# A change to a kernel

A Trainium2 kernel in raw Bass. Each change is traced through the code before it is run; then its result is given, and at the end why.

## The inputs

From the reference program:

~~~python
D_MODEL = 1024
BATCH = 1
SEQ = 512
DEPTH = 1
POOL_WINDOWS = (2, 4, 8, 16)
POOL_WIDTH = D_MODEL // 2
POOL_GROUP = POOL_WIDTH // len(POOL_WINDOWS)
ATTN_WIDTH = D_MODEL - POOL_WIDTH
HEAD_DIM = 64
N_HEADS = ATTN_WIDTH // HEAD_DIM
IN_WIDTH = POOL_WIDTH + 3 * ATTN_WIDTH
MOBA_BLOCK = 256
MOBA_TOP_K = 3
QUERY_CHUNK = 32
NUM_BUCKETS = 32
MAX_DISTANCE = 128
D_FF = 4 * D_MODEL
EPS = 1e-6
kernel_name = "hymba_pool_moba_sandwich_block"
_drawn_inputs = setup_inputs
def setup_inputs(seed: int = 0) -> dict:
    key = jax.random.key(seed)
    ks = jax.random.split(key, 16)
    L = DEPTH
    nrm = lambda k, shape, sc: jax.random.normal(k, shape, jnp.float32) * sc
    gain = lambda k, shape: 1.0 + 0.05 * jax.random.normal(k, shape, jnp.float32)
    return {
        "x": jax.random.normal(ks[0], (BATCH, SEQ, D_MODEL), jnp.float32),
        "g_mix_pre": gain(ks[1], (L, D_MODEL)),
        "w_in": nrm(ks[2], (L, D_MODEL, IN_WIDTH), D_MODEL ** -0.5),
        "w_pool": nrm(ks[3], (L, len(POOL_WINDOWS), POOL_GROUP, POOL_GROUP), POOL_GROUP ** -0.5),
        "pool_scale": 1.0 + 0.1 * jax.random.normal(ks[4], (L, POOL_WIDTH), jnp.float32),
        "rel_bias": nrm(ks[5], (NUM_BUCKETS, N_HEADS), 0.5),
        "g_pool_out": gain(ks[6], (L, POOL_WIDTH)),
        "g_attn_out": gain(ks[7], (L, ATTN_WIDTH)),
        "w_out": nrm(ks[8], (L, D_MODEL, D_MODEL), D_MODEL ** -0.5),
        "g_mix_post": gain(ks[9], (L, D_MODEL)),
        "g_mlp_pre": gain(ks[10], (L, D_MODEL)),
        "w_up": nrm(ks[11], (L, D_MODEL, D_FF), D_MODEL ** -0.5),
        "w_down": nrm(ks[12], (L, D_FF, D_MODEL), D_FF ** -0.5),
        "g_mlp_post": gain(ks[13], (L, D_MODEL)),
    }
def setup_inputs(seed=0):
    import zlib
    import numpy as np
    out = dict(_drawn_inputs(seed))
    spreads = {}
    factors = {}
    for name, (base, spread) in spreads.items():
        noise = np.random.default_rng([zlib.crc32(name.encode()), seed]).standard_normal(out[name].shape)
        drawn = base * np.exp(spread * noise) if base else spread * noise
        out[name] = __import__('jax').numpy.asarray(drawn.astype(out[name].dtype))
    for name, factor in factors.items():
        out[name] = (out[name] * factor).astype(out[name].dtype)
    return out
~~~

## The kernel

This version passes the check below. Parts that the changes do not touch are left out, as marked.

~~~python
from contextlib import ExitStack
import concourse.bass as bass
from concourse import mybir
F32 = mybir.dt.float32
F16 = mybir.dt.float16
ALU = mybir.AluOpType
ACT = mybir.ActivationFunctionType
AX = mybir.AxisListType.X
ds = bass.ds
P = 128
SEQ, D = 512, 1024
NT = SEQ // P
KC = D // P
HALF = 512
POOL_W = D // 2
WINDOWS = (2, 4, 8, 16)
NG = len(WINDOWS)
PAD = max(WINDOWS)
HD = 64
NPAIR = POOL_W // P
STEPS = 2 * NT
D_FF = 4 * D
NF = D_FF // P
BUCKETS = 32
NEAR = 2 * P
SPAN = 3 * P
WS = 32.0
EPS = 1e-6
MASKED = -1e30
UNIT = 1024
RAW = 4
SLOT_V = 0
SLOT_Q, SLOT_K, SLOT_U = 4, 5, 6
U_ORDER = (3, 0, 1, 2)
SLOT_YA, SLOT_YP = 0, 4
SLOT_SQ = 2
SLOT_MIX = (7, 8, 10, 11)
D_WO, D_UP = 8, 12
ND = NF // 2
def loads_until(d):
    return sum(32 if 2 <= e < D_WO else 16 for e in range(d % RAW, d + 1, RAW))
def hybrid_layer(nc, x, w_in, w_pool, pool_scale, rel_bias, g_mix_pre, g_pool_out, g_attn_out,
                 w_out, g_mix_post, g_mlp_pre, w_up, w_down, g_mlp_post, bucket_rows, edge_table, out):
    ctx = ExitStack()
    with ctx:
        def sb(name, shape, dt=F32):
            return ctx.enter_context(nc.sbuf_tensor(name, shape, dt))
        def sem(name):
            return ctx.enter_context(nc.semaphore(name))
        x_tok = sb("x_tok", [P, NT, D])
        hT = sb("hT", [P, 2, KC, SEQ], F16)
        raw = sb("raw", [P, RAW, 2 * UNIT])
        big = sb("big", [P, 16, 2, UNIT], F16)
# ... lines 54 to 64 left out
        stat = sb("stat", [P, 112])
# ... lines 66 to 73 left out
        def by_tile(row):
            return row.rearrange("p (t n) -> p t n", n=P)
        def mix(t):
            return big[:, SLOT_MIX[t], :, :].rearrange("p a n -> p (a n)").bitcast(F32)
        def y_half(slot, c):
            return big[:, slot + c // 2, c % 2, :].rearrange("p (a n) -> p a n", a=2)
# ... lines 80 to 82 left out
        prob = [scr[:, 0:512], scr[:, 512:1024]]
        pT = [scr[:, 1024 + 512 * b:1536 + 512 * b].bitcast(F16).rearrange("p (a n) -> p a n", a=2) for b in range(2)]
        qT = scr[:, 2048:2560].bitcast(F16).rearrange("p (a n) -> p a n", a=2)
        kT = scr[:, 2560:3072].bitcast(F16).rearrange("p (a n) -> p a n", a=2)
        u_pad, win_a, win_b = (scr[:, 3072 + 528 * n:3600 + 528 * n] for n in range(3))
        y_tok = scr[:, 4656:5168].rearrange("p (t n) -> p t n", t=NT)
        junk1 = scr[:, 5168:5680]
        xs2 = [scr[:, 0:1024], scr[:, 1024:2048]]
        row_mix_post, row_mlp_pre, junk2, row_mlp_post = (scr[:, 2048 + 1024 * n:3072 + 1024 * n] for n in range(4))
        relu = [scr[:, 0:512], scr[:, 512:1024]]
        squared = [scr[:, 1024:1536], scr[:, 1536:2048]]
        y_out = [scr[:, 0:1024], scr[:, 1024:2048]]
        ss_x, r_x = stat[:, 0:4], stat[:, 4:8]
        neg_max, row_sum, row_inv = stat[:, 8:12], stat[:, 12:16], stat[:, 16:20]
        ss_attn = stat[:, 20:36]
        r_branches, r_pool, r_attn = stat[:, 36:44], stat[:, 36:40], stat[:, 40:44]
        ss_mix, r_mix, ss_x1, r_x1 = stat[:, 44:48], stat[:, 48:52], stat[:, 52:56], stat[:, 56:60]
        ss_ff, r_ff = stat[:, 60:68], stat[:, 68:72]
        ss_branches, ss_ff_sum = stat[:, 72:80], stat[:, 80:84]
        ss_attn_sum = stat[:, 84:88]
        shifted = stat[:, 88:112]
        bank = [ctx.enter_context(nc.psum_tensor(f"bank{i}", [P, HALF], F32)) for i in range(8)]
        S, PT, O, J = bank[0:2], bank[2:4], bank[4:6], bank[6:8]
        q_psum = J[1][:]
        q_reversed = bass.AP(q_psum.tensor, q_psum.offset + P - 1, [list(q_psum.ap[0]), [P, NT], [-1, P]])
        rows_dram = nc.dram_tensor("diag_rows_dram", (8, SPAN), F32, kind="Internal").ap()
        x_in = [sem(f"x_in{t}") for t in range(NT)]
        raw_in = [sem(f"raw_in{s}") for s in range(RAW)]
        const_in, pre_in, rows_out, bias_in, late_rows_in = (
            sem(n) for n in ("const_in", "pre_in", "rows_out", "bias_in", "late_rows_in"))
        y_stored = [sem(f"y_stored{t}") for t in range(NT)]
        pool_const, pool_step = sem("pool_const"), sem("pool_step")
        x_squared, rx_ready, xs_ready, xT_mm, hT_hi, hT_lo = (
            sem(n) for n in ("x_squared", "rx_ready", "xs_ready", "xT_mm", "hT_hi", "hT_lo"))
        vec_mm, vec_ready, diag_mm, diag_copied, wp_hi, wp_lo = (
            sem(n) for n in ("vec_mm", "vec_ready", "diag_mm", "diag_copied", "wp_hi", "wp_lo"))
        gain_mm, gain_ready = sem("gain_mm"), sem("gain_ready")
        split_hi, split_lo = sem("split_hi"), sem("split_lo")
        first_hi, first_lo = sem("first_hi"), sem("first_lo")
# ... lines 122 to 140 left out
        down_mm, ff_done, ff_squared, ff_ss, rf_ready, ff_scaled, y_ready = (
            sem(n) for n in ("down_mm", "ff_done", "ff_squared", "ff_ss", "rf_ready", "ff_scaled", "y_ready"))
        out_groups = [(br, t, h) for br, t in (("pool", 0), ("pool", 1), ("attn", 0), ("attn", 1), ("pool", 2),
                                               ("attn", 2), ("pool", 3), ("attn", 3)) for h in range(2)]
        def out_bank(br, t, h):
            i = out_groups.index((br, t, h))
            return J[i] if i < 2 else bank[(4, 5, 2, 3, 0, 1)[(i - 2) % 6]]
        block = ctx.enter_context(nc.Block())
        @block.sync
        def _(sp):
            for t in range(NT):
                sp.dma_start(x_tok[:, t, :], x[0, t * P:(t + 1) * P, :]).then_inc(x_in[t], 16)
            w_in_chunks = w_in[0].rearrange("(c p) n -> p c n", p=P)
            w_out_chunks = w_out[0].rearrange("(c p) n -> p c n", p=P)
            w_up_chunks = w_up[0].rearrange("(c p) n -> p c n", p=P)
            w_down_chunks = w_down[0].rearrange("(c p) n -> p c n", p=P)
            scale_rows = pool_scale.rearrange("a (g n) -> (a g) n", n=P)
            gain_rows = g_pool_out.rearrange("a (g n) -> (a g) n", n=P)
            def wait_raw_free(d):
                if d >= RAW:
                    sp.wait_ge(split_lo, d - RAW + 1)
            for d in range(2):
                sp.dma_start(raw[:, d, :].rearrange("p (c n) -> p c n", n=HALF),
                             w_in_chunks[:, 4 * d:4 * d + 4, 3 * POOL_W:4 * POOL_W]).then_inc(raw_in[d], 16)
            columns = []
            for n in range(NPAIR):
                columns += [POOL_W + n * P, 2 * POOL_W + n * P, U_ORDER[n] * P]
            for d in range(2, D_WO):
                if d == RAW:
                    for dst, src in ((rel_tab[0:BUCKETS, :], rel_bias),
                                     (onehot, bucket_rows),
                                     (vec_rows[0:1, :], scale_rows[NG - 1:NG, :]),
                                     (vec_rows[1:NG, :], scale_rows[0:NG - 1, :]),
                                     (vec_rows[NG:NG + 1, :], gain_rows[NG - 1:NG, :]),
                                     (vec_rows[NG + 1:2 * NG, :], gain_rows[0:NG - 1, :]),
                                     (vec_rows[2 * NG:3 * NG, :], g_attn_out.rearrange("a (g n) -> (a g) n", n=P)),
                                     (wp_raw[:, 0:P], w_pool[0, NG - 1]),
                                     (wp_raw[:, P:NG * P].rearrange("p (g n) -> p g n", n=P),
                                      w_pool[0, 0:NG - 1].rearrange("g c n -> c g n")),
                                     (edges[:], bass.AP(edge_table.tensor, edge_table.offset,
                                                        [[0, P], [1, NG * PAD + NG]]))):
                        sp.dma_start(dst, src).then_inc(const_in, 16)
                wait_raw_free(d)
                for e in range(2):
                    c0 = columns[2 * (d - 2) + e]
                    sp.dma_start(raw[:, d % RAW, e * UNIT:(e + 1) * UNIT].rearrange("p (c n) -> p c n", n=P),
                                 w_in_chunks[:, :, c0:c0 + P]).then_inc(raw_in[d % RAW], 16)
            for d in range(D_WO, D_UP):
                wait_raw_free(d)
                c0 = 2 * (d - D_WO)
                sp.dma_start(raw[:, d % RAW, :].rearrange("p (c n) -> p c n", n=D),
                             w_out_chunks[:, c0:c0 + 2, :]).then_inc(raw_in[d % RAW], 16)
            with sp.Fori(0, ND // RAW) as i:
                for s in range(RAW):
                    sp.wait_ge(split_lo, i * RAW + (D_UP + s - RAW + 1))
                    sp.dma_start(raw[:, s, :].rearrange("p (c n) -> p c n", n=2 * P),
                                 w_up_chunks[:, :, ds(i * (RAW * 2 * P) + s * 2 * P, 2 * P)]).then_inc(raw_in[s], 16)
            with sp.Fori(0, ND // RAW) as i:
                for s in range(RAW):
                    sp.wait_ge(split_lo, i * RAW + (D_UP + ND + s - RAW + 1))
                    sp.dma_start(raw[:, s, :].rearrange("p (c n) -> p c n", n=D),
                                 w_down_chunks[:, ds(i * (2 * RAW) + 2 * s, 2), :]).then_inc(raw_in[s], 16)
            for t in range(NT):
                for h in range(2):
                    cols = slice(h * HALF, (h + 1) * HALF)
                    sp.wait_ge(y_ready, 2 * t + h + 1)
                    sp.dma_start(out[0, t * P:(t + 1) * P, cols], y_out[t % 2][:, cols]).then_inc(y_stored[t], 16)
            for t in range(NT):
                sp.wait_ge(y_stored[t], 32)
        @block.gpsimd
        def _(pool):
            steps = [0]
            used = [0]
            def link(ins):
                steps[0] += 1
                ins.then_inc(pool_step, 1)
                pool.wait_ge(pool_step, steps[0])
            def diagonal(tile, base, step):
                link(nc.gpsimd.memset(tile[:], 0.0))
                link(nc.gpsimd.affine_select(out=tile[:], in_=tile[:], compare_op=ALU.not_equal, fill=1.0, base=base,
                                             pattern=[[step, P]], channel_multiplier=1))
# ... lines 222 to 227 left out
            pool.sem_inc(pool_const, 1)
            def rsqrt(dst, src, n, scale, eps):
                v = shifted[:, used[0]:used[0] + n]
                used[0] += n
                link(nc.gpsimd.tensor_scalar(v, src, scale, eps, ALU.mult, ALU.add))
                return nc.gpsimd.tensor_tensor(dst, v, nhalf[:, 0:n], ALU.pow)
            for t in range(NT):
                pool.wait_ge(x_squared, t + 1)
                rsqrt(r_x[:, t:t + 1], ss_x[:, t:t + 1], 1, 1.0 / D, EPS).then_inc(rx_ready, 1)
            pool.wait_ge(diag_copied, 1)
            pool.dma_start(rows_dram, diag_row).then_inc(rows_out, 16)
            pool.wait_ge(rows_out, 16)
            pool.dma_start(bias.rearrange("p (h n) -> p h n", n=NEAR),
                           bass.AP(rows_dram.tensor, 0, [[1, P], [SPAN, 8], [1, NEAR]])).then_inc(bias_in, 16)
            pool.wait_ge(wp_hi, 1)
            link(nc.gpsimd.tensor_scalar(wp_raw, wp_raw, WS, None, ALU.mult))
            nc.gpsimd.tensor_tensor(wp[:, NG * P:2 * NG * P], wp_raw, wp[:, 0:NG * P], ALU.subtract).then_inc(wp_lo, 1)
            def add_squares(n):
                total = sq_pool[:, 0:SEQ]
                return nc.gpsimd.tensor_tensor(total, total, sq_pool[:, n * SEQ:(n + 1) * SEQ], ALU.add)
            for n in range(NG):
                g = U_ORDER[n]
                w = WINDOWS[g]
                pool.wait_ge(u_copied, n + 1)
                if n == 0:
                    nc.gpsimd.memset(win_a[:, 0:PAD], 0.0)
                    link(nc.gpsimd.memset(win_b[:, 0:PAD], 0.0))
                    pool.wait_ge(const_in, 16 * 10)
                    pool.wait_ge(pad_ready, 1)
                else:
                    pool.wait_ge(mixed_ready, n)
                src, step = u_pad, 1
                dst, other = (win_a, win_b) if g % 2 == 0 else (win_b, win_a)
                while step < w:
                    link(nc.gpsimd.tensor_tensor(dst[:, PAD:], src[:, PAD:], src[:, PAD - step:PAD + SEQ - step],
                                                 ALU.add))
                    src, dst, other, step = dst, other, dst, 2 * step
                nc.gpsimd.tensor_tensor(src[:, PAD:2 * PAD], src[:, PAD:2 * PAD], edges[:, g * PAD:(g + 1) * PAD],
                                        ALU.mult).then_inc(window_ready, 1)
                if n >= 2:
                    pool.wait_ge(pm_sq, n)
                    link(add_squares(n - 1))
            pool.wait_ge(pm_sq, NG)
            add_squares(NG - 1).then_inc(squares_ready, 1)
            pool.wait_ge(branch_ss, 1)
            rsqrt(r_branches, ss_branches, 2 * NT, WS * WS / POOL_W, WS * WS * EPS).then_inc(branch_r_ready, 1)
            for t in range(NT):
                pool.wait_ge(mix_squared, t + 1)
                rsqrt(r_mix[:, t:t + 1], ss_mix[:, t:t + 1], 1, 1.0 / D, EPS).then_inc(rm_ready, 1)
                pool.wait_ge(x1_squared, t + 1)
                rsqrt(r_x1[:, t:t + 1], ss_x1[:, t:t + 1], 1, 1.0 / D, EPS).then_inc(r1_ready, 1)
            for t in range(NT):
                pool.wait_ge(ff_squared, 2 * (t + 1))
                link(nc.gpsimd.tensor_tensor(ss_ff_sum[:, t:t + 1], ss_ff[:, 2 * t:2 * t + 1],
                                             ss_ff[:, 2 * t + 1:2 * t + 2], ALU.add))
                rsqrt(r_ff[:, t:t + 1], ss_ff_sum[:, t:t + 1], 1, 1.0 / D, WS * WS * EPS).then_inc(rf_ready, 1)
        def pre_gain(c):
            return vecs[:, 5 * NG + c:5 * NG + c + 1]
        def split_dst(d, part):
            if d < D_WO:
                return big[:, 2 * d:2 * d + 2, part, :]
            if d < D_UP:
                return wo[:, 2 * (d - D_WO):2 * (d - D_WO) + 2, part, :]
            if d == D_UP + 2 * ND - 1:
                return wo[:, 0:2, part, :]
            r = 2 * (d % 2)
            return ring[:, r:r + 2, part, :]
        def raw_halves(d):
            return raw[:, d % RAW, :].rearrange("p (s n) -> p s n", s=2)
        def split_hi_op(act, d, i=0):
            act.wait_ge(raw_in[d % RAW], i * 16 + loads_until(d))
            nc.scalar.activation(split_dst(d, 0), raw_halves(d), ACT.Copy, scale=WS).then_inc(split_hi, 1)
        def split_lo_op(dve, d, i=0):
            dve.wait_ge(split_hi, i * RAW + (d + 1))
            nc.vector.scalar_tensor_tensor(out=split_dst(d, 1), in0=raw_halves(d), scalar=WS, in1=split_dst(d, 0),
                                           op0=ALU.mult, op1=ALU.subtract).then_inc(split_lo, 1)
        @block.scalar
        def _(act):
            act.dma_start(pre_rows, g_mix_pre.rearrange("a (c n) -> (a c) n", n=P)).then_inc(pre_in, 16)
            act.wait_ge(pool_const, 1)
            nc.scalar.activation(junk0[:, 0:1], ones[:], ACT.Square).then_inc(table_loaded, 1)
            act.wait_ge(table_loaded, 1)
            for t in range(NT):
                act.wait_ge(x_in[t], 16)
                if t >= 1:
                    act.wait_ge(x_squared, t)
                nc.scalar.activation(junk0, x_tok[:, t, :], ACT.Square,
                                     accum_out=ss_x[:, t:t + 1]).then_inc(x_squared, 1)
            def input_hi(chunks):
                for c in chunks:
                    act.wait_ge(xT_mm, c + 1)
                    nc.scalar.activation(hT[:, 0, c, :], bank[c][:], ACT.Copy, scale=pre_gain(c)).then_inc(hT_hi, 1)
            act.wait_ge(raw_in[0], 16)
            nc.scalar.activation(big[:, 0, 0, :], raw[:, 0, 0:UNIT], ACT.Copy, scale=WS).then_inc(first_hi, 1)
            input_hi(range(0, 4))
            nc.scalar.activation(big[:, 1, 0, :], raw[:, 0, UNIT:2 * UNIT], ACT.Copy, scale=WS).then_inc(split_hi, 1)
            input_hi(range(4, KC))
            for d in range(1, D_WO):
                split_hi_op(act, d)
            act.wait_ge(const_in, 16 * 10)
            nc.scalar.activation(wp[:, 0:NG * P], wp_raw, ACT.Copy,
                                 scale=WS).then_inc(wp_hi, 1)
            for t in range(NT):
                act.wait_ge(v_mm, t + 1)
                nc.scalar.activation(v_hi[:, t, :], bank[t][:], ACT.Copy, scale=1 / WS).then_inc(v_hi_done, 1)
            split_hi_op(act, D_WO)
            split_hi_op(act, D_WO + 1)
            def qk_parts(p):
                act.wait_ge(qk_proj, 2 * p + 2)
                nc.scalar.activation(kT[:, 0, :], J[0][:], ACT.Copy, scale=1 / WS).then_inc(qk_hi, 1)
                nc.scalar.activation(by_tile(qT[:, 0, :]), q_reversed, ACT.Copy, scale=1 / WS / 8).then_inc(qk_hi, 1)
            def exp_step(p, s):
                n = (s % NT + 1) * P
                act.wait_ge(max_ready, p * STEPS + (s + 1))
                if s >= 2:
                    act.wait_ge(pT_mm, p * STEPS + (s - 1))
                c = s % 4
                nc.scalar.activation(prob[s % 2][:, 0:n], S[s % 2][:, 0:n], ACT.Exp, bias=neg_max[:, c:c + 1],
                                     accum_out=row_sum[:, c:c + 1]).then_inc(exp_done, 1)
            def pool_branch_hi(p, src):
                act.wait_ge(pm_mm, p + 1)
                nc.scalar.activation(sq_pool[:, ds(p * SEQ, SEQ)], src[:], ACT.Square,
                                     scale=vecs[:, ds(p + 3 * NG, 1)]).then_inc(pm_sq, 1)
                nc.scalar.activation(flat[:, ds(p * UNIT + SLOT_YP * 2 * UNIT, SEQ)], src[:], ACT.Copy,
                                     scale=vecs[:, ds(p + 4 * NG, 1)]).then_inc(pm_hi, 1)
            def pair(p, last):
                exp_step(p, 0)
                act.wait_ge(u_mm, p + 1)
                nc.scalar.activation(u_pad[:, PAD:], O[0][:], ACT.Copy, scale=1 / WS).then_inc(u_copied, 1)
                for s in range(STEPS):
                    n = (s % NT + 1) * P
                    act.wait_ge(pT_mm, p * STEPS + (s + 1))
                    if s >= 2:
                        act.wait_ge(pv_mm, p * STEPS + (s - 1))
                    nc.scalar.activation(pT[s % 2][:, 0, 0:n], PT[s % 2][:, 0:n], ACT.Copy).then_inc(pT_hi, 1)
                    if s + 1 < STEPS:
                        exp_step(p, s + 1)
                    if s == 5:
                        act.wait_ge(pooled, p + 1)
                        nc.scalar.activation(flat[:, ds((p * 3 + SLOT_U) * (2 * UNIT), SEQ)], win_a[:, PAD:],
                                             ACT.Copy).then_inc(mixed_hi, 1)
                if last:
                    pool_branch_hi(p, S[0])
# ... lines 371 to 380 left out
                nc.scalar.activation(y_chunk, PT[0][:], ACT.Copy,
                                     scale=vecs[:, ds(p + 2 * NG, 1)]).then_inc(yT_hi, 1)
                if not last:
                    pool_branch_hi(p, O[1])
# ... lines 385 to 398 left out
            def pool_share(t):
                for h in range(2):
                    act.wait_ge(outp_mm, 2 * t + h + 1)
                    nc.scalar.activation(mix(t)[:, h * HALF:(h + 1) * HALF], out_bank("pool", t, h)[:], ACT.Copy,
                                         scale=r_pool[:, t:t + 1]).then_inc(outp_scaled, 1)
            def mix_square(t):
                act.wait_ge(mix_ready, 2 * (t + 1))
                if t >= 1:
                    act.wait_ge(x1_squared, t)
                nc.scalar.activation(junk2, mix(t), ACT.Square, accum_out=ss_mix[:, t:t + 1]).then_inc(mix_squared, 1)
            def x1_square(t):
                act.wait_ge(x1_ready, t + 1)
                act.wait_ge(mix_squared, t + 1)
                nc.scalar.activation(junk2, x_tok[:, t, :], ACT.Square,
                                     accum_out=ss_x1[:, t:t + 1]).then_inc(x1_squared, 1)
            def input2_hi(t):
                for h in range(2):
                    act.wait_ge(x1T_mm, 2 * t + h + 1)
                    nc.scalar.activation(hT[:, 0, 4 * h:4 * h + 4, t * P:(t + 1) * P],
                                         J[h][:].rearrange("p (c n) -> p c n", n=P), ACT.Copy).then_inc(h2_hi, 1)
            act.wait_ge(branch_r_ready, 1)
            pool_share(0)
# ... lines 421 to 435 left out
            with act.Fori(0, ND // RAW) as i:
                for dd in range(RAW):
                    for e in range(2):
                        j = 2 * dd + e
                        act.wait_ge(up_mm, i * (2 * RAW) + (j + 1))
                        if j >= 2:
                            act.wait_ge(sq_done, i * (2 * RAW) + (j - 1))
                        nc.scalar.activation(relu[j % 2], bank[j % 4][:], ACT.Relu, scale=1 / WS).then_inc(relu_done, 1)
                        act.wait_ge(relu_done, i * (2 * RAW) + (j + 1))
                        nc.scalar.activation(flat[:, ds(i * (2 * RAW * UNIT) + j * UNIT, SEQ)], relu[j % 2],
# ... lines 446 to 455 left out
            for t in range(NT):
                for h in range(2):
                    act.wait_ge(ff_done, 2 * t + h + 1)
                    if 2 * t + h:
                        act.wait_ge(ff_squared, 2 * t + h)
                    nc.scalar.activation(junk2[:, 0:HALF], bank[2 * t + h][:], ACT.Square,
                                         accum_out=ss_ff[:, 2 * t + h:2 * t + h + 1]).then_inc(ff_squared, 1)
        @block.vector
        def _(dve):
            dve.sem_inc(yT_lo, 1)
            dve.sem_inc(pm_lo, 1)
            dve.wait_ge(gain_mm, 1)
            nc.vector.tensor_copy(vecs[:, 5 * NG:5 * NG + KC], bank[7][:, 0:KC]).then_inc(gain_ready, 1)
            for t in range(NT):
                dve.wait_ge(rx_ready, t + 1)
                nc.vector.tensor_scalar(xs[t], x_tok[:, t, :], r_x[:, t:t + 1], None, ALU.mult).then_inc(xs_ready, 1)
            dve.wait_ge(gain_ready, 1)
            def input_lo(chunks):
                for c in chunks:
                    dve.wait_ge(hT_hi, c + 1)
                    nc.vector.scalar_tensor_tensor(out=hT[:, 1, c, :], in0=bank[c][:], scalar=pre_gain(c), in1=hT[:, 0, c, :],
                                                   op0=ALU.mult, op1=ALU.subtract).then_inc(hT_lo, 1)
            dve.wait_ge(first_hi, 1)
            nc.vector.scalar_tensor_tensor(out=big[:, 0, 1, :], in0=raw[:, 0, 0:UNIT], scalar=WS, in1=big[:, 0, 0, :],
                                           op0=ALU.mult, op1=ALU.subtract).then_inc(first_lo, 1)
            input_lo(range(0, 4))
            dve.wait_ge(split_hi, 1)
            nc.vector.scalar_tensor_tensor(out=big[:, 1, 1, :], in0=raw[:, 0, UNIT:2 * UNIT], scalar=WS,
                                           in1=big[:, 1, 0, :], op0=ALU.mult, op1=ALU.subtract).then_inc(split_lo, 1)
            input_lo(range(4, KC))
            split_lo_op(dve, 1)
            split_lo_op(dve, 2)
            dve.wait_ge(diag_mm, 1)
            nc.vector.tensor_copy(diag_row, bank[4][0:8, 0:SPAN]).then_inc(diag_copied, 1)
            dve.wait_ge(vec_mm, 1)
            nc.vector.tensor_copy(vecs[:, 0:3 * NG], bank[5][:, 0:3 * NG]).then_inc(vec_ready, 1)
            dve.wait_ge(vec_ready, 1)
            nc.vector.tensor_scalar(vecs[:, 3 * NG:4 * NG], vecs[:, 0:NG], 1 / WS, None, ALU.mult).then_inc(vec_ready, 1)
            dve.wait_ge(vec_ready, 2)
            nc.vector.tensor_tensor(vecs[:, 4 * NG:5 * NG], vecs[:, 3 * NG:4 * NG], vecs[:, NG:2 * NG],
                                    ALU.mult).then_inc(vec_ready, 1)
            nc.vector.memset(u_pad[:, 0:PAD], 0.0).then_inc(pad_ready, 1)
            for d in range(3, D_WO):
                split_lo_op(dve, d)
            for t in range(NT):
                dve.wait_ge(v_hi_done, t + 1)
                nc.vector.scalar_tensor_tensor(out=v_lo[:, t, :], in0=bank[t][:], scalar=1 / WS, in1=v_hi[:, t, :],
                                               op0=ALU.mult, op1=ALU.subtract).then_inc(v_lo_done, 1)
            for d in range(D_WO, D_WO + 2):
                split_lo_op(dve, d)
            def qk_parts(p):
                dve.wait_ge(qk_hi, 2 * p + 1)
                nc.vector.scalar_tensor_tensor(out=kT[:, 1, :], in0=J[0][:], scalar=1 / WS, in1=kT[:, 0, :],
                                               op0=ALU.mult, op1=ALU.subtract).then_inc(qk_lo, 1)
                dve.wait_ge(qk_hi, 2 * p + 2)
                nc.vector.scalar_tensor_tensor(out=by_tile(qT[:, 1, :]), in0=q_reversed, scalar=1 / WS / 8,
                                               in1=by_tile(qT[:, 0, :]), op0=ALU.mult,
                                               op1=ALU.subtract).then_inc(qk_lo, 1)
            def max_step(p, s):
                i, h, b = s % NT, s // NT, s % 2
                n = (i + 1) * P
                near = min(NEAR, n)
                dve.wait_ge(score_mm, p * STEPS + (s + 1))
                nc.vector.tensor_tensor(S[b][:, n - near:n], S[b][:, n - near:n],
                                        bias[:, ds(p * (2 * NEAR) + (h * NEAR + NEAR - near), near)],
                                        ALU.add).then_inc(biased, 1)
                dve.wait_ge(biased, p * STEPS + (s + 1))
                c = s % 4
                nc.vector.tensor_reduce(neg_max[:, c:c + 1], S[b][:, 0:n], AX, ALU.max,
                                        negate=True).then_inc(max_ready, 1)
            def norm_step(p, s):
                i, h = s % NT, s // NT
                c = s % 4
                dve.wait_ge(pv_mm, p * STEPS + (s + 1))
                dve.wait_ge(inv_ready, p * STEPS + (s + 1))
                nc.vector.tensor_scalar(y_tok[:, i, h * HD:(h + 1) * HD], O[s % 2][:, 0:HD], row_inv[:, c:c + 1],
                                        None, ALU.mult).then_inc(y_normed, 1)
            def pool_branch_lo(p, src):
                dve.wait_ge(pm_sq, p + 1)
                dve.wait_ge(pm_hi, p + 1)
                place = p * UNIT + SLOT_YP * 2 * UNIT
                nc.vector.scalar_tensor_tensor(out=flat[:, ds(place + SEQ, SEQ)], in0=src[:],
                                               scalar=vecs[:, ds(p + 4 * NG, 1)], in1=flat[:, ds(place, SEQ)],
                                               op0=ALU.mult, op1=ALU.subtract).then_inc(pm_lo, 1)
            def pair(p, last):
                max_step(p, 0)
                for s in range(STEPS):
# ... lines 543 to 549 left out
                    nc.vector.tensor_tensor(pT[s % 2][:, 1, 0:n], PT[s % 2][:, 0:n], pT[s % 2][:, 0, 0:n],
                                            ALU.subtract).then_inc(pT_lo, 1)
                    if s >= 1:
                        norm_step(p, s - 1)
                    if s == 4:
                        dve.wait_ge(window_ready, p + 1)
                        nc.vector.scalar_tensor_tensor(out=win_a[:, PAD:], in0=win_a[:, PAD:],
                                                       scalar=edges[:, ds(p + NG * PAD, 1)], in1=u_pad[:, PAD:],
                                                       op0=ALU.mult, op1=ALU.subtract).then_inc(pooled, 1)
                    if s == 6:
                        dve.wait_ge(mixed_hi, p + 1)
                        place = (p * 3 + SLOT_U) * (2 * UNIT)
                        nc.vector.tensor_tensor(flat[:, ds(place + SEQ, SEQ)], win_a[:, PAD:],
                                                flat[:, ds(place, SEQ)], ALU.subtract).then_inc(mixed_ready, 1)
                if not last:
                    qk_parts(p + 1)
# ... lines 566 to 581 left out
            nc.vector.tensor_reduce(ss_attn_sum, ss_attn.rearrange("p (c t) -> p t c", c=NPAIR), AX,
                                    ALU.add).then_inc(attn_ss, 1)
            split_lo_op(dve, D_UP - 2)
            split_lo_op(dve, D_UP - 1)
            dve.wait_ge(branch_ss_mm, 1)
            nc.vector.tensor_copy(ss_branches, S[1][:, 0:2 * NT]).then_inc(branch_ss, 1)
            split_lo_op(dve, D_UP)
            split_lo_op(dve, D_UP + 1)
            dve.wait_ge(branch_r_ready, 1)
            dve.wait_ge(late_rows_in, 16 * 3)
            def add_shares(t):
                for h in range(2):
                    dve.wait_ge(outa_mm, 2 * t + h + 1)
                    dve.wait_ge(outp_scaled, 2 * t + h + 1)
                    m = mix(t)[:, h * HALF:(h + 1) * HALF]
                    nc.vector.scalar_tensor_tensor(out=m, in0=out_bank("attn", t, h)[:], scalar=r_attn[:, t:t + 1],
                                                   in1=m, op0=ALU.mult, op1=ALU.add).then_inc(mix_ready, 1)
            def residual(t):
                dve.wait_ge(rm_ready, t + 1)
                nc.vector.scalar_tensor_tensor(out=mix(t), in0=mix(t), scalar=r_mix[:, t:t + 1], in1=row_mix_post,
                                               op0=ALU.mult, op1=ALU.mult).then_inc(mix_scaled, 1)
                dve.wait_ge(mix_scaled, t + 1)
                nc.vector.tensor_tensor(x_tok[:, t, :], x_tok[:, t, :], mix(t), ALU.add).then_inc(x1_ready, 1)
            def norm_x1(t):
                dve.wait_ge(r1_ready, t + 1)
                if t >= 2:
                    dve.wait_ge(x1T_mm, 2 * (t - 1))
                nc.vector.scalar_tensor_tensor(out=xs2[t % 2], in0=x_tok[:, t, :], scalar=r_x1[:, t:t + 1],
                                               in1=row_mlp_pre, op0=ALU.mult, op1=ALU.mult).then_inc(xs2_ready, 1)
            def input2_lo(t):
                for h in range(2):
                    dve.wait_ge(h2_hi, 2 * t + h + 1)
                    nc.vector.tensor_tensor(hT[:, 1, 4 * h:4 * h + 4, t * P:(t + 1) * P],
                                            J[h][:].rearrange("p (c n) -> p c n", n=P),
                                            hT[:, 0, 4 * h:4 * h + 4, t * P:(t + 1) * P],
                                            ALU.subtract).then_inc(h2_lo, 1)
            add_shares(0)
            residual(0)
# ... lines 620 to 633 left out
            with dve.Fori(0, ND // RAW) as i:
                for dd in range(RAW):
                    for e in range(2):
                        j = 2 * dd + e
                        dve.wait_ge(relu_done, i * (2 * RAW) + (j + 1))
                        if j >= 2:
                            dve.wait_ge(a_lo, i * (2 * RAW) + (j - 1))
                        nc.vector.tensor_tensor(squared[j % 2], relu[j % 2], relu[j % 2], ALU.mult).then_inc(sq_done, 1)
                        dve.wait_ge(sq_done, i * (2 * RAW) + (j + 1))
                        dve.wait_ge(a_hi, i * (2 * RAW) + (j + 1))
                        nc.vector.tensor_tensor(flat[:, ds(i * (2 * RAW * UNIT) + (j * UNIT + SEQ), SEQ)],
                                                squared[j % 2],
                                                flat[:, ds(i * (2 * RAW * UNIT) + j * UNIT, SEQ)],
                                                ALU.subtract).then_inc(a_lo, 1)
                    split_lo_op(dve, D_UP + 2 + dd, i)
                dve.wait_ge(a_lo, i * (2 * RAW) + 2 * RAW)
            with dve.Fori(0, ND // RAW - 1) as i:
                for dd in range(RAW):
                    split_lo_op(dve, D_UP + ND + 2 + dd, i)
            for dd in range(2):
                split_lo_op(dve, D_UP + 2 * ND - 2 + dd)
            for t in range(NT):
                dve.wait_ge(rf_ready, t + 1)
                if t >= 2:
                    dve.wait_ge(y_stored[t - 2], 32)
                for h in range(2):
                    cols = slice(h * HALF, (h + 1) * HALF)
                    nc.vector.scalar_tensor_tensor(out=y_out[t % 2][:, cols], in0=bank[2 * t + h][:],
                                                   scalar=r_ff[:, t:t + 1], in1=row_mlp_post[:, cols], op0=ALU.mult,
                                                   op1=ALU.mult).then_inc(ff_scaled, 1)
                    dve.wait_ge(ff_scaled, 2 * t + h + 1)
                    nc.vector.tensor_tensor(y_out[t % 2][:, cols], y_out[t % 2][:, cols], x_tok[:, t, cols],
                                            ALU.add).then_inc(y_ready, 1)
        @block.tensor
        def _(pe):
            def passes(dst, w_hi, w_lo, m_hi, m_lo, first, final):
                nc.tensor.matmul(dst, w_hi, m_hi, start=first, stop=False)
                nc.tensor.matmul(dst, w_hi, m_lo, start=False, stop=False)
                return nc.tensor.matmul(dst, w_lo, m_hi, start=False, stop=final)
            pe.wait_ge(pool_const, 1)
            pe.wait_ge(pre_in, 16)
            nc.tensor.transpose(bank[7][:, 0:KC], pre_rows, ident[0:KC, 0:KC]).then_inc(gain_mm, 1)
            for t in range(NT):
                pe.wait_ge(xs_ready, t + 1)
                for c in range(KC):
                    ins = nc.tensor.transpose(bank[c][:, t * P:(t + 1) * P], xs[t][:, c * P:(c + 1) * P], ident[:])
                    if t == NT - 1:
                        ins.then_inc(xT_mm, 1)
            for c in range(KC):
                pe.wait_ge(hT_lo, max(c + 1, NT))
                if c == 0:
                    pe.wait_ge(first_lo, 1)
                elif c == 2 or c == 4:
                    pe.wait_ge(split_lo, c // 2)
                w = big[:, SLOT_V + c // 2, :, (c % 2) * HALF:(c % 2) * HALF + HALF]
                for t in range(NT):
                    ins = passes(bank[t][:], hT[:, 0, c, t * P:(t + 1) * P], hT[:, 1, c, t * P:(t + 1) * P],
                                 w[:, 0, :], w[:, 1, :], c == 0, c == KC - 1)
                    if c == KC - 1:
                        ins.then_inc(v_mm, 1)
                if c == 4:
                    pe.wait_ge(hT_lo, 6)
                    pe.wait_ge(const_in, 16 * 10)
                    nc.tensor.matmul(bank[4][0:8, 0:SPAN], rel_tab, onehot, start=True, stop=True).then_inc(diag_mm, 1)
                    nc.tensor.transpose(bank[5][:, 0:3 * NG], vec_rows, ident[0:3 * NG, 0:3 * NG]).then_inc(vec_mm, 1)
            def project(dst, slot, chunks):
                for c in chunks:
                    ins = passes(dst, flat[:, ds(slot * (2 * UNIT) + c * P, P)],
                                 flat[:, ds(slot * (2 * UNIT) + (UNIT + c * P), P)],
                                 hT[:, 0, c, :], hT[:, 1, c, :], c == 0, c == KC - 1)
                return ins
            def scores(p, s):
                i, h, b = s % NT, s // NT, s % 2
                n = (i + 1) * P
                if s >= 2:
                    pe.wait_ge(exp_done, p * STEPS + (s - 1))
                rows = slice(h * HD, (h + 1) * HD)
                passes(S[b][:, 0:n], qT[rows, 0, i * P:(i + 1) * P], qT[rows, 1, i * P:(i + 1) * P],
                       kT[rows, 0, 0:n], kT[rows, 1, 0:n], True, True).then_inc(score_mm, 1)
            def transpose_probs(p, s):
                pe.wait_ge(exp_done, p * STEPS + (s + 1))
                if s == 0:
                    pe.wait_ge(yT_lo, p + 1)
                for j in range(s % NT + 1):
                    ins = nc.tensor.transpose(PT[s % 2][:, j * P:(j + 1) * P], prob[s % 2][:, j * P:(j + 1) * P],
                                              ident[:])
                ins.then_inc(pT_mm, 1)
            def outputs(p, s):
                i, h, b = s % NT, s // NT, s % 2
                pe.wait_ge(pT_lo, p * STEPS + (s + 1))
                if s >= 2:
                    pe.wait_ge(y_normed, p * STEPS + (s - 1))
                for j in range(i + 1):
                    cols = ds(p * P + h * HD, HD)
                    ins = passes(O[b][:, 0:HD], pT[b][:, 0, j * P:(j + 1) * P], pT[b][:, 1, j * P:(j + 1) * P],
                                 v_hi[:, j, cols], v_lo[:, j, cols], j == 0, j == i)
                ins.then_inc(pv_mm, 1)
            def fill(p, s):
                chunks = range(2 * (s % 4), 2 * (s % 4) + 2)
                if s < 4:
                    ins = project(J[1][:], p * 3 + (SLOT_Q + 3), chunks)
                else:
                    ins = project(J[0][:], p * 3 + (SLOT_K + 3), chunks)
                if s % 4 == 3:
                    ins.then_inc(qk_proj, 1)
            def pool_product(p, dst):
                pe.wait_ge(mixed_ready, p + 1)
                place = (p * 3 + SLOT_U) * (2 * UNIT)
                passes(dst[:], wp[:, ds(p * P, P)], wp[:, ds(p * P + NG * P, P)], flat[:, ds(place, SEQ)],
                       flat[:, ds(place + SEQ, SEQ)], True, True).then_inc(pm_mm, 1)
            def out_chunks(i, chunks):
                br, t, h = out_groups[i]
                for n in chunks:
                    y, w_chunk = (y_half(SLOT_YP, n), U_ORDER[n]) if br == "pool" else (y_half(SLOT_YA, n), NG + n)
                    w = wo[:, w_chunk, :, h * HALF:(h + 1) * HALF]
                    ins = passes(out_bank(br, t, h)[:], y[:, 0, t * P:(t + 1) * P], y[:, 1, t * P:(t + 1) * P],
                                 w[:, 0, :], w[:, 1, :], n == 0, n == NG - 1)
                if n == NG - 1:
                    ins.then_inc(outp_mm if br == "pool" else outa_mm, 1)
            def pair(p, last):
                pe.wait_ge(qk_lo, p * 2 + 2)
# ... lines 755 to 783 left out
                if not last:
                    pool_product(p, O[1])
            pe.wait_ge(split_lo, 3)
            pe.wait_ge(hT_lo, KC)
            project(J[1][:], SLOT_Q, range(KC)).then_inc(qk_proj, 1)
            project(J[0][:], SLOT_K, range(KC)).then_inc(qk_proj, 1)
            pe.wait_ge(split_lo, D_WO)
            project(O[0][:], SLOT_U, range(0, 4))
            pe.wait_ge(v_lo_done, NT)
# ... lines 793 to 796 left out
            def transpose_x1(t):
                pe.wait_ge(xs2_ready, t + 1)
                for h in range(2):
                    if t >= 1:
                        pe.wait_ge(h2_lo, 2 * (t - 1) + h + 1)
                    for c in range(4):
                        ins = nc.tensor.transpose(J[h][:, c * P:(c + 1) * P],
                                                  xs2[t % 2][:, (4 * h + c) * P:(4 * h + c + 1) * P], ident[:])
                    ins.then_inc(x1T_mm, 1)
# ... lines 806 to 818 left out
            for i in range(4, len(out_groups)):
                br, t, h = out_groups[i]
                if (br, t, h) == ("attn", 0, 0):
                    pe.wait_ge(split_lo, D_UP)
                if (br, t, h) == ("attn", 1, 1):
                    pe.wait_ge(branch_ss, 1)
# ... lines 825 to 829 left out
                if i >= 8:
                    before, t0, h0 = out_groups[i - 6]
                    pe.wait_ge(outp_scaled if before == "pool" else mix_ready, 2 * t0 + h0 + 1)
                out_chunks(i, range(NG))
            transpose_x1(2)
            def up(j, e, r, cols=slice(0, SEQ)):
                for c in range(KC):
                    w = slice((c % 4) * 2 * P + e * P, (c % 4) * 2 * P + (e + 1) * P)
                    ins = passes(bank[j][:, cols], ring[:, r + c // 4, 0, w], ring[:, r + c // 4, 1, w],
                                 hT[:, 0, c, cols], hT[:, 1, c, cols], c == 0, c == KC - 1)
                return ins
            pe.wait_ge(split_lo, D_UP + 1)
            pe.wait_ge(h2_lo, 2 * (NT - 2))
            pe.wait_ge(outp_scaled, 2 * NT)
            up(0, 0, 0, slice(0, SEQ - 2 * P))
            pe.wait_ge(h2_lo, 2 * (NT - 1))
            up(0, 0, 0, slice(SEQ - 2 * P, SEQ - P))
            up(1, 1, 0, slice(0, SEQ - P))
            pe.wait_ge(split_lo, D_UP + 2)
            up(2, 0, 2, slice(0, SEQ - P))
            transpose_x1(NT - 1)
            pe.wait_ge(h2_lo, 2 * NT)
            for j in range(3):
                up(j, j % 2, j // 2 * 2, slice(SEQ - P, SEQ)).then_inc(up_mm, 1)
            up(3, 1, 2).then_inc(up_mm, 1)
            with pe.Fori(1, ND // 2) as i:
                for dd in range(2):
                    pe.wait_ge(split_lo, i * 2 + (D_UP + dd + 1))
                    for e in range(2):
                        up(2 * dd + e, e, 2 * dd).then_inc(up_mm, 1)
            pe.wait_ge(relu_done, NF)
            for b in range(2 * NT):
                nc.tensor.matmul(bank[b][:, 0:1], zero16[:], zero16[:, 0:1], start=True, stop=False,
                                 skip_group_check=True)
            def down(j, w, tiles, halves=(0, 1)):
                for t in tiles:
                    for h in halves:
                        for part_a, part_w in ((0, 0), (0, 1), (1, 0)):
                            ins = nc.tensor.matmul(bank[2 * t + h][:],
                                                   flat[:, ds(j * UNIT + (part_a * SEQ + t * P), P)],
                                                   w[:, part_w, h * HALF:(h + 1) * HALF], start=False,
                                                   stop=False, skip_group_check=True)
                return ins
            with pe.Fori(0, ND // RAW - 1) as i:
                for dd in range(RAW):
                    pe.wait_ge(split_lo, i * RAW + (D_UP + ND + dd + 1))
                    pe.wait_ge(a_lo, i * (2 * RAW) + (2 * dd + 2))
                    for e in range(2):
# ... lines 878 to 880 left out
            for dd in range(2):
                pe.wait_ge(split_lo, D_UP + 2 * ND - RAW + dd + 1)
                for e in range(2):
                    ins = down(NF - 2 * RAW + 2 * dd + e, ring[:, 2 * dd + e], range(NT))
                ins.then_inc(down_mm, 1)
            pe.wait_ge(split_lo, D_UP + 2 * ND)
            for t in range(NT):
                for h in range(2):
                    for e in range(4):
                        ins = down(NF - 4 + e, ring[:, e] if e < 2 else wo[:, e - 2], [t], [h])
                    ins.then_inc(ff_done, 1)
_INS = ['x', 'w_in', 'w_pool', 'pool_scale', 'rel_bias', 'g_mix_pre', 'g_pool_out', 'g_attn_out', 'w_out',
        'g_mix_post', 'g_mlp_pre', 'w_up', 'w_down', 'g_mlp_post']
# ... lines 894 to 907 left out
def kernel(**inputs):
# ... lines 909 to 915 left out
    for name, a in [(n, inputs[n]) for n in _INS] + [("bucket_rows", rows), ("edge_table", edges)]:
        a = _np.ascontiguousarray(a)
        arrays[f"in_{name}_dram"] = a
        args.append(nc.dram_tensor(f"in_{name}_dram", a.shape, _mybir.dt.from_np(a.dtype), kind="ExternalInput").ap())
    args.append(nc.dram_tensor("out_0_dram", (1, SEQ, D), _mybir.dt.float32, kind="ExternalOutput").ap())
# ... lines 921 to 924 left out
~~~

## The check

Each version is built for the chip and then run in the instruction-level simulator with its race detector on. The run must end, and the outputs must be finite and agree with the reference within bounds. A version can fail by a data race, a semaphore race, a deadlock, NaN or inf, wrong values, a read of memory that it has not written, or a refusal by the build. The simulator fills memory that was never written with NaN and refuses most reads of bytes that still belong to an earlier tile.

## Change 1, to the kernel above

~~~diff
--- before.py
+++ after.py
@@ -98,7 +98,7 @@
         r_branches, r_pool, r_attn = stat[:, 36:44], stat[:, 36:40], stat[:, 40:44]
         ss_mix, r_mix, ss_x1, r_x1 = stat[:, 44:48], stat[:, 48:52], stat[:, 52:56], stat[:, 56:60]
         ss_ff, r_ff = stat[:, 60:68], stat[:, 68:72]
-        ss_branches, ss_ff_sum = stat[:, 72:80], stat[:, 80:84]
+        ss_branches, half_ff = stat[:, 72:80], stat[:, 80:84]
         ss_attn_sum = stat[:, 84:88]
         shifted = stat[:, 88:112]
         bank = [ctx.enter_context(nc.psum_tensor(f"bank{i}", [P, HALF], F32)) for i in range(8)]
@@ -277,10 +277,11 @@
                 pool.wait_ge(x1_squared, t + 1)
                 rsqrt(r_x1[:, t:t + 1], ss_x1[:, t:t + 1], 1, 1.0 / D, EPS).then_inc(r1_ready, 1)
             for t in range(NT):
-                pool.wait_ge(ff_squared, 2 * (t + 1))
-                link(nc.gpsimd.tensor_tensor(ss_ff_sum[:, t:t + 1], ss_ff[:, 2 * t:2 * t + 1],
-                                             ss_ff[:, 2 * t + 1:2 * t + 2], ALU.add))
-                rsqrt(r_ff[:, t:t + 1], ss_ff_sum[:, t:t + 1], 1, 1.0 / D, WS * WS * EPS).then_inc(rf_ready, 1)
+                pool.wait_ge(ff_squared, 2 * t + 1)
+                link(nc.gpsimd.tensor_scalar(half_ff[:, t:t + 1], ss_ff[:, 2 * t:2 * t + 1], 1.0 / D, WS * WS * EPS,
+                                             ALU.mult, ALU.add))
+                pool.wait_ge(ff_squared, 2 * t + 2)
+                rsqrt(r_ff[:, t:t + 1], ss_ff[:, 2 * t + 1:2 * t + 2], 1, 1.0 / D, half_ff[:, t:t + 1]).then_inc(rf_ready, 1)
         def pre_gain(c):
             return vecs[:, 5 * NG + c:5 * NG + c + 1]
         def split_dst(d, part):
@@ -313,14 +314,17 @@
                     act.wait_ge(x_squared, t)
                 nc.scalar.activation(junk0, x_tok[:, t, :], ACT.Square,
                                      accum_out=ss_x[:, t:t + 1]).then_inc(x_squared, 1)
+            def first_split_hi(unit, cols):
+                return nc.scalar.activation(big[:, unit, 0, cols], raw_halves(0)[:, unit, cols], ACT.Copy, scale=WS)
             def input_hi(chunks):
                 for c in chunks:
                     act.wait_ge(xT_mm, c + 1)
                     nc.scalar.activation(hT[:, 0, c, :], bank[c][:], ACT.Copy, scale=pre_gain(c)).then_inc(hT_hi, 1)
             act.wait_ge(raw_in[0], 16)
-            nc.scalar.activation(big[:, 0, 0, :], raw[:, 0, 0:UNIT], ACT.Copy, scale=WS).then_inc(first_hi, 1)
+            first_split_hi(0, slice(0, HALF)).then_inc(first_hi, 1)
             input_hi(range(0, 4))
-            nc.scalar.activation(big[:, 1, 0, :], raw[:, 0, UNIT:2 * UNIT], ACT.Copy, scale=WS).then_inc(split_hi, 1)
+            first_split_hi(0, slice(HALF, UNIT)).then_inc(first_hi, 1)
+            first_split_hi(1, slice(0, UNIT)).then_inc(split_hi, 1)
             input_hi(range(4, KC))
             for d in range(1, D_WO):
                 split_hi_op(act, d)
@@ -475,13 +479,16 @@
                     dve.wait_ge(hT_hi, c + 1)
                     nc.vector.scalar_tensor_tensor(out=hT[:, 1, c, :], in0=bank[c][:], scalar=pre_gain(c), in1=hT[:, 0, c, :],
                                                    op0=ALU.mult, op1=ALU.subtract).then_inc(hT_lo, 1)
+            def first_split_lo(unit, cols):
+                return nc.vector.scalar_tensor_tensor(out=big[:, unit, 1, cols], in0=raw_halves(0)[:, unit, cols], scalar=WS,
+                                                      in1=big[:, unit, 0, cols], op0=ALU.mult, op1=ALU.subtract)
             dve.wait_ge(first_hi, 1)
-            nc.vector.scalar_tensor_tensor(out=big[:, 0, 1, :], in0=raw[:, 0, 0:UNIT], scalar=WS, in1=big[:, 0, 0, :],
-                                           op0=ALU.mult, op1=ALU.subtract).then_inc(first_lo, 1)
+            first_split_lo(0, slice(0, HALF)).then_inc(first_lo, 1)
             input_lo(range(0, 4))
+            dve.wait_ge(first_hi, 2)
+            first_split_lo(0, slice(HALF, UNIT)).then_inc(first_lo, 1)
             dve.wait_ge(split_hi, 1)
-            nc.vector.scalar_tensor_tensor(out=big[:, 1, 1, :], in0=raw[:, 0, UNIT:2 * UNIT], scalar=WS,
-                                           in1=big[:, 1, 0, :], op0=ALU.mult, op1=ALU.subtract).then_inc(split_lo, 1)
+            first_split_lo(1, slice(0, UNIT)).then_inc(split_lo, 1)
             input_lo(range(4, KC))
             split_lo_op(dve, 1)
             split_lo_op(dve, 2)
@@ -653,17 +660,19 @@
             for dd in range(2):
                 split_lo_op(dve, D_UP + 2 * ND - 2 + dd)
             for t in range(NT):
-                dve.wait_ge(rf_ready, t + 1)
+                halves = [slice(h * HALF, (h + 1) * HALF) for h in range(2)]
                 if t >= 2:
                     dve.wait_ge(y_stored[t - 2], 32)
                 for h in range(2):
-                    cols = slice(h * HALF, (h + 1) * HALF)
-                    nc.vector.scalar_tensor_tensor(out=y_out[t % 2][:, cols], in0=bank[2 * t + h][:],
-                                                   scalar=r_ff[:, t:t + 1], in1=row_mlp_post[:, cols], op0=ALU.mult,
-                                                   op1=ALU.mult).then_inc(ff_scaled, 1)
-                    dve.wait_ge(ff_scaled, 2 * t + h + 1)
-                    nc.vector.tensor_tensor(y_out[t % 2][:, cols], y_out[t % 2][:, cols], x_tok[:, t, cols],
-                                            ALU.add).then_inc(y_ready, 1)
+                    dve.wait_ge(ff_squared, 2 * t + h + 1)
+                    nc.vector.tensor_tensor(y_out[t % 2][:, halves[h]], bank[2 * t + h][:], row_mlp_post[:, halves[h]],
+                                            ALU.mult).then_inc(ff_scaled, 1)
+                dve.wait_ge(ff_scaled, 2 * t + 2)
+                dve.wait_ge(rf_ready, t + 1)
+                for h in range(2):
+                    y = y_out[t % 2][:, halves[h]]
+                    nc.vector.scalar_tensor_tensor(out=y, in0=y, scalar=r_ff[:, t:t + 1], in1=x_tok[:, t, halves[h]],
+                                                   op0=ALU.mult, op1=ALU.add).then_inc(y_ready, 1)
         @block.tensor
         def _(pe):
             def passes(dst, w_hi, w_lo, m_hi, m_lo, first, final):
@@ -681,8 +690,8 @@
                         ins.then_inc(xT_mm, 1)
             for c in range(KC):
                 pe.wait_ge(hT_lo, max(c + 1, NT))
-                if c == 0:
-                    pe.wait_ge(first_lo, 1)
+                if c < 2:
+                    pe.wait_ge(first_lo, c + 1)
                 elif c == 2 or c == 4:
                     pe.wait_ge(split_lo, c // 2)
                 w = big[:, SLOT_V + c // 2, :, (c % 2) * HALF:(c % 2) * HALF + HALF]
@@ -846,8 +855,9 @@
             up(0, 0, 0, slice(SEQ - 2 * P, SEQ - P))
             up(1, 1, 0, slice(0, SEQ - P))
             pe.wait_ge(split_lo, D_UP + 2)
-            up(2, 0, 2, slice(0, SEQ - P))
+            up(2, 0, 2, slice(0, P))
             transpose_x1(NT - 1)
+            up(2, 0, 2, slice(P, SEQ - P))
             pe.wait_ge(h2_lo, 2 * NT)
             for j in range(3):
                 up(j, j % 2, j // 2 * 2, slice(SEQ - P, SEQ)).then_inc(up_mm, 1)
~~~

### Trace

1. The diff, in order.
- stat columns 80:84 are renamed from `ss_ff_sum` to `half_ff`.
- Pool tail: `half_ff` is made from ss_ff column 2t after `ff_squared` 2t+1. The `rsqrt` then takes column 2t+1, with `half_ff` in the `eps` place.
- Scalar engine: the first split of raw slot 0 becomes three pieces, with `first_hi` reaching 2.
- Vector engine: the same three pieces, with `first_lo` reaching 2.
- Vector tail: both halves are multiplied by `row_mlp_post` after `ff_squared`, then scaled by `r_ff` and added to x_tok after `rf_ready`.
- Tensor engine, V loop: `first_lo` is awaited at c=0 and c=1.
- Tensor engine, `up(2, 0, 2, ...)` is cut at column P, with `transpose_x1(NT - 1)` between the parts.

2. Pool arithmetic. `half_ff = ss_ff[2t]/D + WS*WS*EPS`, and inside `rsqrt` v = ss_ff[2t+1]/D + half_ff. The sum is (a+b)/D + WS²·EPS, the old value. The constant enters once. The power with `nhalf` is unchanged.

3. Is the pointer operand legal and ready? `half_ff[:, t:t + 1]` is a [P,1] fp32 column in SBUF, beside an immediate first scalar, and no PSUM is touched. Its writer is wrapped in `link`, which increments `pool_step` and waits for the full count, so the eight cores are joined before the read. The later `pool.wait_ge(ff_squared, 2 * t + 2)` covers the odd column. For t=0 the waits are 1 and 2; for t=3 they are 7 and 8. The scalar engine's tail increments `ff_squared` eight times, once per (t,h). When column 2t is read, that engine may be writing column 2t+1, which is other bytes. `half_ff` lies below `ss_attn_sum` at 84, so nothing overlaps.

4. The `shifted` budget: 4 columns for x, 8 for the branches, 8 for mix and x1, 4 for ff, which is 24, the whole of 88:112. The count of `rsqrt` calls did not change.

5. First split, addresses. `raw_halves(0)[:, unit, cols]` is raw slot 0 at unit*1024+cols, and the destination is big[:, unit, part, cols]. Pieces (0, 0:512), (0, 512:1024) and (1, 0:1024) cover exactly the old two. Shapes match: [P,512], [P,512], [P,1024].

6. First split, who reads what. c=0 reads `big[:, 0, :, 0:512]` after `first_lo` 1; c=1 reads columns 512:1024 after `first_lo` 2; c=2 and c=3 read slot 1 after `split_lo` 1. The vector piece for columns 512:1024 follows `dve.wait_ge(first_hi, 2)`, and the slot 1 piece follows `split_hi` 1. Each reader has its writer behind a wait.

7. Could the moved piece make a cycle? Scalar order: first_hi 1, hT_hi 1..4, first_hi 2, split_hi 1, hT_hi 5..8. Vector order: first_lo 1, hT_lo 1..4, first_lo 2, split_lo 1, hT_lo 5..8. `input_hi` needs only `xT_mm`, which the tensor engine finishes before the V loop. At c=0 that engine needs hT_lo 4 and first_lo 1, at c=1 first_lo 2, both reachable without any V matmul. Banks 0 to 3 are overwritten only after hT_lo 4. Closed.

8. Reuse of raw slot 0: the sync engine waits `split_lo` 1 for d=4. That increment comes on the vector queue, a strict FIFO, after both unit 0 pieces; before it the vector engine waited on `first_hi` 2 and `split_hi` 1, so the scalar reads are done too. The counts of `split_hi` and `split_lo` are unchanged, so the later formulas hold.

9. Vector tail, PSUM. Does dropping the early `rf_ready` expose a bank? Bank 2t+h is read after `ff_squared` 2t+h+1. That square ran after `ff_done` 2t+h+1, the last matmul into the bank, and was itself the scalar engine's read of it. For t=0, h=0 the scalar engine can already be on bank 1 and the tensor engine on bank 2 or later: different banks. For t=3, h=1 the wait is 8 and nothing else is left. Both reads keep one PSUM input per instruction.

10. Vector tail, y_out. `y_out[0]` overlays `relu` and `y_out[1]` overlays `squared`. The readers of `relu` are the scalar engine's copy into flat (before `a_hi`) and the vector square. The vector engine waited on `a_hi` and `a_lo` for every trip before this tail. For t=2 and t=3 the wait `y_stored[t - 2]` ≥ 32 still precedes the first write. `row_mlp_post` starts at scr 5120 and `junk2` ends there, so the scalar squares do not touch it; it is awaited through `late_rows_in`.

11. In-place update: `ff_scaled` reaches 2t+2 before either half is read back, 2 at t=0 and 8 at t=3. `r_ff` is guarded by `rf_ready` t+1. The result is (bank·gain)·r + x, the old product in another order, with fp32 rounding only. Output equals in0 element for element. `y_ready` still rises in (t,h) order, matching 2t+h+1 on the sync side. Pool's rf chain needs only `ff_squared`, so there is no cycle.

12. The cut `up`. The parts on bank 2 cover columns 0:128 and 128:384, then 384:512. Each starts with c=0 and ends with c=7 before the next begins. A PSUM rule in the Trainium skill says that a start clears the bank's written bits and not its data, so columns already finished survive; no group in bank 2 is open when another starts. The transpose between them writes J, banks 6 and 7.

13. Is the earlier transpose safe? It waits `xs2_ready` 4 and `h2_lo` 5 and 6; 6 was already awaited by `pe.wait_ge(h2_lo, 2 * (NT - 1))`. `norm_x1(3)` needs `x1T_mm` 4 and `r1_ready` 4, neither of which comes from `up(2)`, which increments nothing. Part of the vector order there is left out, but the removed dependency can only make the transpose less late.

14. New overlap: the scalar and vector engines can write hT columns 384:512 while the second part reads columns 128:384. These are disjoint, and `h2_lo` 6 covers tiles 0 to 2. The final columns still follow `h2_lo` 8. `relu` overwrites xs2 memory only after `up_mm`, which comes after the transposes. Ring halves 2:4 still follow `split_lo` D_UP+2, and `up_mm` still comes after all parts, so ring reuse is not released early.

15. Weighing: no failure was found. The riskiest new access is the early read of bank 2t+h in the vector tail, closed by `dve.wait_ge(ff_squared, 2 * t + h + 1)`. Next is the `half_ff` pointer, closed by `link`. The forecast is that the version passes.

Verdict before the run: it passes the check (chance of passing: 95 in 100).

### Result

The version passed the check.

## Why change 1 passed

A near version failed with a data race:

~~~text
PsumBankConflict: PSUM bank conflict (core 0): Activation READ(bank0) and the earlier DVE READ(bank0) both use PSUM bank 0, partitions 0-31, and nothing orders them: the earlier instruction is DVE instruction #346 and engine Activation is only synchronized with DVE instructions through #345.
Prior Instruction I-1595 : DVE TensorTensor wait:S[ff_done]>=1 out=[dt.float32@scr_set:[[6144, 128], [1, 512]]] in=[dt.float32@bank0_set:[[512, 128], [1, 512]], dt.float32@scr_set+5120:[[6144, 128], [1, 512]]] op=AluOpType.mult  update:S[ff_scaled]++1
[cut]
~~~

From that version to this one (the hunks that bear on the fault; 4 others are left out):

~~~diff
--- before.py
+++ after.py
@@ -659,5 +665,5 @@
                     dve.wait_ge(y_stored[t - 2], 32)
                 for h in range(2):
-                    dve.wait_ge(ff_done, 2 * t + h + 1)
+                    dve.wait_ge(ff_squared, 2 * t + h + 1)
                     nc.vector.tensor_tensor(y_out[t % 2][:, halves[h]], bank[2 * t + h][:], row_mlp_post[:, halves[h]],
                                             ALU.mult).then_inc(ff_scaled, 1)
~~~

The easiest place to break is the vector tail. The multiplication by `row_mlp_post` now runs before `rf_ready`, so it reads `bank[2 * t + h]` close to the scalar engine's `ACT.Square` read of the same bank. The line that keeps them apart is `dve.wait_ge(ff_squared, 2 * t + h + 1)`. The increment it needs is attached to that Square, which itself waited for `ff_done` 2t+h+1, so both the last matmul and the scalar read have finished.

The near version had `dve.wait_ge(ff_done, 2 * t + h + 1)` there. At t=0, h=0 both engines were released by `ff_done` 1. The message names DVE I-1595, waiting `S[ff_done]>=1`, and an Activation read of bank0 with nothing between them. The rule is that two engines may not use one PSUM bank and 32-partition quadrant unordered, even when both only read. The message states it, and the Trainium skill's PSUM page says that a ScalarE read with a VectorE read collides on trn2.

Before the change, `dve.wait_ge(rf_ready, t + 1)` came first. The Pool engine raised it only after `ff_squared` 2(t+1), which covered both halves. The late `y_out` update is still held by `ff_scaled` 2t+2 and `rf_ready` t+1.

The trace in hindsight. Step 9 decided it. It asked whether dropping the early `rf_ready` exposes a bank, and closed the question with the wait on `ff_squared`, noting that the Square was "the scalar engine's read of it". The near version's failure is exactly the case without that order.

One word in step 10 is wrong, and no conclusion is. Recounted: `shifted` 4+8+8+4 = 24, `first_lo` 1 and 2, `h2_lo` 5 and 6 for `transpose_x1(3)`, columns 128, 384 and 512.

Step 13 rests partly on left-out vector lines and says so. Step 10 calls the scalar instruction that reads `relu` a copy into flat. Its end is left out, but the vector engine subtracts what it wrote from `squared[j % 2]`, so it must write the square in fp16. It reads the same bytes before `a_hi` either way, so the argument about reuse stands. The pass settles, for the simulator only, the moved transpose, the cut `up` and the pointer operand `half_ff`.

To carry over. When a change moves a PSUM read ahead of a wait it used to follow, check what that wait also ordered: another engine's read of the same bank and quadrant needs an order, and a wait on the matmul that filled the bank does not give it.
